# A change to a kernel

A Trainium2 kernel in Tile. Each change is traced through the code before it is run; then its result is given, and at the end why.

## The inputs

From the reference program:

~~~python
D_MODEL = 1024
BATCH = 1
SEQ = 256
DEPTH = 2
DN_HEADS = 4
DN_DK = 128
DN_DV = 128
DN_CONV = 4
DN_CHUNK = 64
DN_WIDTH = DN_HEADS * DN_DV
POOL_WINDOWS = (2, 4, 8, 16)
POOL_GROUP = 128
POOL_WIDTH = POOL_GROUP * len(POOL_WINDOWS)
SA_HEADS = 4
SA_HEAD_DIM = 128
SA_WIDTH = SA_HEADS * SA_HEAD_DIM
IDX_HEADS = 4
IDX_DIM = 64
TOPK_MAX = 256
Q_BLOCK = 128
ROPE_THETA = 10000.0
NORM_EPS = 1e-6
N_BRANCH = 3
BRANCH_WIDTH = 512
SPLIT_SIZES = (DN_WIDTH, DN_WIDTH, DN_WIDTH, DN_WIDTH, DN_HEADS, DN_HEADS,
               POOL_WIDTH, POOL_WIDTH,
               SA_WIDTH, SA_WIDTH, SA_WIDTH, SA_WIDTH, IDX_HEADS * IDX_DIM, IDX_DIM, IDX_HEADS,
               N_BRANCH * D_MODEL)
IN_WIDTH = sum(SPLIT_SIZES)
HEAD_DIM = 64
H_SB = 4
H_FOX = 4
H_MLA = 4
H_DIL = 4
N_HEADS_OUT = H_SB + H_FOX + H_MLA + H_DIL
D_MIX = N_HEADS_OUT * HEAD_DIM
MLA_Q_LORA = 256
MLA_KV_LORA = 128
MLA_NOPE = 64
MLA_ROPE = 32
MLA_V = HEAD_DIM
N_BR = len(DIL_BRANCHES)
N_GROUPS = 4
def setup_inputs(seed=0):
    out = dict(first_inputs(seed))
    for name, value in second_inputs(seed + 1).items():
        if name != "x":
            out[name + "_2"] = value
    return out
def setup_inputs(seed=0):
    import zlib
    import numpy as np
    out = dict(_drawn_inputs(seed))
    spreads = {}
    factors = {'gate_b': 7.077,
     'dn_onorm': 4.514,
     'q_norm': 8.0,
     'k_norm': 8.0,
     'b_forget_2': 8.0,
     'g_cq_2': 8.0,
     'g_ckv_2': 8.0,
     'g_head_2': 5.798,
     'b_group_2': 8.0,
     'b_expert_2': 6.697}
    for name, (base, spread) in spreads.items():
        noise = np.random.default_rng([zlib.crc32(name.encode()), seed]).standard_normal(out[name].shape)
        drawn = base * np.exp(spread * noise) if base else spread * noise
        out[name] = jnp.asarray(drawn.astype(out[name].dtype))
    for name, factor in factors.items():
        out[name] = (out[name] * factor).astype(out[name].dtype)
    return out
~~~

## The kernel

This version passes the check below. Parts that the changes do not touch are left out, as marked.

~~~python
import math
from contextlib import ExitStack, contextmanager
from itertools import chain, cycle
import numpy as np
import concourse.bass as bass
import concourse.tile as tile
from concourse import mybir
F32 = mybir.dt.float32
F32R = mybir.dt.float32r
BF16 = mybir.dt.bfloat16
I32 = mybir.dt.int32
AF = mybir.ActivationFunctionType
OP = mybir.AluOpType
AX = mybir.AxisListType
PSUM = bass.MemoryType.PSUM
T = 256
D = 1024
DEPTH = 2
NEG = -1.0e30
MARK = -3.0e38
SLOTS = 64
NE = 16
ALPHA = (2.0 * DEPTH) ** 0.25
THETA = 10000.0
TOPK = 64
MAGIC = 1597463007.0
AHEAD = 2
ASIDE = ("qc", "kc")
LOG_EXP = "natural_log_exp_and_others"
EXP_TANH = "exp_and_others"
SILU_K = 4
HOLD = 7
HOLD_AT = -1
FULL_A = (1, 5)
LO_G = (1, 3, 5)
WR = 4
WM = 3
WE = 14
WC = 4
RING = 5
OUT_ORDER = (0, 1, 4, 5, 6, 7, 2, 3)
ONE = dict(w4=14, w4s=2, w2=4, w2n=11, w2s=1, w1=14, w1n=13, w1s=3, hi=3, lo=3, j=1)
ONE_P = dict(pd=3, p=2, pn=3)
TWO = dict(w4=18, w4b=5, w2=4, w2a=6, w2b=6, w1=2, w1a=6, w1b=4, wo=4, hi=3, lo=3)
MIX_P = dict(pd=2, p=1, pa=2, pb=3)
MOE_P = dict(p=4, pacc=4)
SLOTS_W = [("w4", 8)] * 18 + [("w4b", 8)] * 5 + [("w2", 4)] * 4 + [("w2b", 4)] * 6 + [("ring", 8)] * RING
SLOTS_1 = [("wo", 8)] * 2 + [("hi", 8), ("lo", 8)] + [("w1", 2)] * 2 + [("w1a", 2)] * 6 + [("w1b", 2)] * 2 + [("w2a", 4)] * 5 + [("x", 8)] * 2
FIRST, SOON = 37, [4, 5, 6, 7]
def _rope(half):
    j = np.arange(half, dtype=np.float32)
    inv = (np.float32(THETA) ** (-(j / np.float32(half)))).astype(np.float32)
    ang = np.arange(T, dtype=np.float32)[:, None] * inv[None, :]
    c, s = np.cos(ang), np.sin(ang)
    lay = lambda a: a.reshape(2, 128, 2 * half).transpose(1, 0, 2).reshape(128, 4 * half)
    return lay(np.concatenate([c, c], 1)), lay(np.concatenate([-s, s], 1))
# ... lines 57 to 113 left out
_FO, _FC, _BO, _BC, _BANDA, _BANDB = _consts()
_PV = {}
_W1 = {}
_W2 = {}
def _lay_t(w):
    k, n = w.shape
    return list(w.reshape(k // 128, 128, n // 128, 128).transpose(2, 1, 0, 3).reshape(n // 128, 128, k))
def _lay_n(w, kk):
    k, n = w.shape
    c = w.reshape(k // 128, 128, n).transpose(1, 0, 2)
    return [c[:, i:i + kk].reshape(128, -1) for i in range(0, k // 128, kk)]
def _pieces(groups, index):
    out = []
    for name, ps in groups:
        index[name] = (len(out), [p.shape[1] for p in ps])
        for p in ps:
            if p.shape[1] < 1024:
                p = np.concatenate([p, np.zeros((128, 1024 - p.shape[1]), p.dtype)], 1)
            out.append(p)
    return np.stack(out)
def _first_pieces(start, n):
    widths = {i0 + j: w for i0, ws in _W1.values() for j, w in enumerate(ws)}
    return [(i, widths[i]) for i in range(start, start + n)]
def arrays(inputs):
    cols = []
    def add(name, a):
        a = np.asarray(a).reshape(-1, 128)
        _PV[name] = (sum(c.shape[0] for c in cols), a.shape[0])
        cols.append(a)
# ... lines 143 to 155 left out
    p1, p2 = [], []
# ... lines 157 to 195 left out
class K:
    def __init__(self, tc, ctx, I, out, stop=None):
        self.tc, self.nc, self.I, self.out, self.stop = tc, tc.nc, I, out, stop
        nc, self.ctx = tc.nc, ctx
        pool = lambda name, bufs, **k: ctx.enter_context(tc.tile_pool(name=name, bufs=bufs, **k))
# ... lines 201 to 205 left out
        const = lambda name, n, dt=F32: self.cp.tile([128, n], dt, name=name)
        self.x = self.xp.tile([128, 2, D], F32, name="x")
        xin = I["x"][0].rearrange("(b p) d -> p b d", p=128)
        nf, nb, nv, nr = _FO["ca"][0], _BO["ident2"][0], _PV["norm_g0"][0], DEPTH * 24
        fc, bc, pv, rv = const("fc", nf), const("bc", nb, BF16), const("pv", nv), const("rv", nr)
        self.first = ctx.enter_context(ExitStack())
        op = self.first.enter_context(tc.tile_pool(name="onec", bufs=1))
        self.sm = self.first.enter_context(tc.tile_pool(name="small1", bufs=2))
        fc1 = op.tile([128, _FC.shape[1] - nf], F32, name="fc1")
        bc1 = op.tile([128, _BC.shape[1] - nb], BF16, name="bc1")
        pv1, rv1 = op.tile([128, I["pv"].shape[1] - nv], F32, name="pv1"), op.tile([128, DEPTH * 264], F32, name="rv1")
# ... lines 217 to 219 left out
        self.last = self.hold = None
        self.warmer = op.tile([128, 512], BF16, name="warmer")
# ... lines 222 to 240 left out
        self.bc = bc
# ... lines 242 to 250 left out
    def phase(self, name, bufs):
        with self.tc.tile_pool(name=name, bufs=1, reuse_waits="tile") as self.wp:
            self.bufs = bufs
            yield
    @contextmanager
    def banks(self, name, bufs):
        with self.tc.tile_pool(name=name, bufs=1, space=PSUM, reuse_waits="tile") as self.pp:
            self.pbufs, self.sub = bufs, ""
            yield
    def _t(self, tag, n, name, shape, dt):
        tag = tag + self.sub if tag + self.sub in self.bufs else tag
        t = self.wp.tile([128, n], dt, name=name, tag=tag, bufs=self.bufs[tag])
        if len(shape) < 2:
            return t
        t = t[:, :math.prod(shape)]
        letters = "abcd"[:len(shape)]
        return t.rearrange("p (%s) -> p %s" % (" ".join(letters), " ".join(letters)),
                           **dict(zip(letters[:-1], shape[:-1])))
    def w4(self, name, *shape, dt=F32):
        return self._t("w4", 1024, name, shape, dt)
    def w2(self, name, *shape, dt=F32):
        return self._t("w2", 512, name, shape, dt)
    def w1(self, name, *shape, dt=F32):
        return self._t("w1", 256, name, shape, dt)
    def big(self, name, n, dt=F32):
        ts = [self.w4(name, 4, T, dt=dt) for _ in range((n + 3) // 4)]
        return [ts[i // 4][:, i % 4] for i in range(n)]
    def s(self, name, *shape, bufs=2, dt=F32):
        return self.sm.tile([128] + list(shape), dt, name=name, bufs=bufs)
    def junk(self, n):
        return self.sm.tile([128, n], BF16, name="junk", tag="junk%d" % n + self.sub, bufs=1)
    def bank(self, tag=None):
        if tag is None:
            tag = "p" + self.sub if "p" + self.sub in self.pbufs else "p"
        return self.pp.tile([128, 512], F32, name=tag, tag=tag, bufs=self.pbufs[tag])
    def dbank(self):
        return self.bank("pd")
    def bank4(self):
        return self.bank().rearrange("p (h n) -> p h n", h=4)
    def mm(self, out, lhsT, rhs, start, stop):
        self.last = self.nc.tensor.matmul(out, lhsT, rhs, start=start, stop=stop, skip_group_check=True)
    def mm3(self, out, lhsT, rhs, start, stop):
        self.mm(out, lhsT[0], rhs[0], start, False)
        self.mm(out, lhsT[0], rhs[1], False, False)
        self.mm(out, lhsT[1], rhs[0], False, stop)
    def warm(self, n, tag=None):
        behind = self.last
        ps = self.bank(tag)[:, :self.warmer.shape[1]]
        for i in range(n):
            self.mm(ps, self.warmer[:, 0:128], self.warmer, True, True)
            if behind is not None:
                self.after(self.last, behind)
    def tr(self, out, in_):
        n = in_.shape[0]
        self.nc.tensor.transpose(out, in_, self.c["ident"][:n, :n])
    def seed(self, out, in_, first):
        self.nc.tensor.matmul(out, in_, self.c["ident"], start=first, stop=False, is_transpose=True,
                              skip_group_check=True)
    def load(self, src, n=1024):
        t = self.ring.tile([128, 1024], F32, name="w", tag="w")
        self.nc.sync.dma_start(t[:, :n], src)
        return t[:, :n]
    def split(self, a, hi, lo, eng=None):
        r = self.nc.scalar.copy(hi, a)
        (eng or self.nc.vector).tensor_tensor(lo, a, hi.bitcast(F32), op=OP.subtract)
        return r
    def piece(self, src, n, name, eng=None):
        w = self.early.pop(0) if self.early else self.load(src, n)
        hi = self.wp.tile([128, 1024], F32R, name="hi", tag="hi", bufs=self.bufs["hi"])[:, :n]
        lo = self.wp.tile([128, 1024], F32R, name="lo", tag="lo", bufs=self.bufs["hi"])[:, :n]
        r = self.split(w, hi, lo, eng or (self.nc.gpsimd if self.ahead > 0 or name in ASIDE else None))
        self.ahead -= 1
        if self.ahead == HOLD_AT and self.hold is not None:
            self.after(r, self.hold)
            self.hold = None
        return hi, lo
    def group(self, blk, l, name):
        if name in self.prepared:
            yield from self.prepared.pop(name)
            return
        i0, ns = (_W1 if blk == 1 else _W2)[name]
        for j, n in enumerate(ns):
            yield self.piece(self.I["p%d" % blk][l, i0 + j, :, :n], n, name)
    def proj_t(self, blk, l, name, act, use, per=1):
        kk = len(act[0])
        i, ps = 0, None
# ... lines 337 to 349 left out
    def proj_n(self, blk, l, name, act, n, use, extra=None):
        kk = len(act[0])
        k, g, ps = 0, 0, None
# ... lines 353 to 370 left out
    def rsqrt(self, dst, a):
        V = self.nc.vector
        sh = list(a.shape)
        t = self.sm.tile(sh, F32, name="rsq_t", tag="rsq_t" + self.sub)
        h = self.sm.tile(sh, F32, name="rsq_h", tag="rsq_h" + self.sub)
        V.tensor_scalar(dst.bitcast(I32), a.bitcast(I32), -0.5, MAGIC, op0=OP.mult, op1=OP.add)
        V.tensor_scalar(h, a, -0.5, None, op0=OP.mult)
        for _ in range(3):
            V.tensor_tensor(t, dst, dst, op=OP.mult)
            V.tensor_tensor(t, t, h, op=OP.mult)
            V.scalar_tensor_tensor(dst, t, 1.5, dst, op0=OP.add, op1=OP.mult)
    def power(self, dst, a, scale, eps):
        A = self.nc.scalar
        A.activation(dst, a, AF.Ln, scale=scale, bias=self.c[eps])
        return A.activation(dst, dst, AF.Exp, scale=-0.5)
    def rstd(self, dst, a, scale, eps):
        self.nc.vector.tensor_scalar(a, a, scale, eps, op0=OP.mult, op1=OP.add)
        self.rsqrt(dst, a)
    def softplus(self, dst, src, shape):
        nc = self.nc
        t = self.s("sp", *shape)
        nc.scalar.activation(t, src, AF.Abs)
        nc.scalar.activation(t, t, AF.Exp, scale=-1.0)
        nc.scalar.activation(t, t, AF.Ln, bias=1.0)
        nc.vector.scalar_tensor_tensor(dst, src, 0.0, t, op0=OP.max, op1=OP.add)
# ... lines 396 to 410 left out
    def after(self, a, b):
        self.tc.add_manual_dep(a.ins, b.ins.name, mybir.DependencyInfo(
            mybir.DependencyClass.NoSync, mybir.DependencyReason.DATA), reason="order")
    def preload(self, table, b):
        r = self.nc.scalar.preload_act_table_set(table)
        self.after(r, b)
        return r
    def transposed(self, src, name, scale=None, bias=None, keep=True, banks=(None,)):
        V, A, G = self.nc.vector, self.nc.scalar, self.nc.gpsimd
# ... lines 420 to 443 left out
    def rope(self, dst, src, cos, sin, half):
        V = self.nc.vector
        n = src.shape[1]
        bc = lambda a: a[:, None, :].to_broadcast([128, n, a.shape[1]])
        t = self.w2("ropet")[:, :n * 2 * half].rearrange("p (n d) -> p n d", n=n)
        V.tensor_tensor(t[:, :, :half], src[:, :, half:], bc(sin[:, :half]), op=OP.mult)
        V.tensor_tensor(t[:, :, half:], src[:, :, :half], bc(sin[:, half:]), op=OP.mult)
        V.tensor_tensor(dst, src, bc(cos), op=OP.mult)
        return t
    def softmax(self, ps, scale, dst):
        V = self.nc.vector
        mx = self.s("mx", 6, bufs=6)
        n = len(ps)
        for i, p in enumerate(ps):
            V.tensor_reduce(mx[:, i:i + 1], p, axis=AX.X, op=OP.max)
        m = mx[:, 0:1]
        if n == 2:
            V.tensor_tensor(m, m, mx[:, 1:2], op=OP.max)
        if isinstance(scale, float):
            V.tensor_scalar(mx[:, 2:3], m, -scale, None, op0=OP.mult)
        else:
            V.tensor_scalar(mx[:, 2:3], m, scale, -1.0, op0=OP.mult, op1=OP.mult)
        o = 0
        for i, p in enumerate(ps):
            w = p.shape[1]
            self.nc.scalar.activation(dst[:, o:o + w], p, AF.Exp, bias=mx[:, 2:3], scale=scale,
                                      accum_out=mx[:, 3 + i:4 + i])
            o += w
        if n == 2:
            V.tensor_tensor(mx[:, 3:4], mx[:, 3:4], mx[:, 4:5], op=OP.add)
        V.reciprocal(mx[:, 5:6], mx[:, 3:4])
        V.tensor_scalar(dst, dst, mx[:, 5:6], None, op0=OP.mult)
    def square(self, tb, hf, vector=False):
        if vector:
            a = self.x[:, tb, hf * 512:(hf + 1) * 512]
            self.nc.vector.scalar_tensor_tensor(self._t("j", 512, "junk", (), BF16), a, 1.0, a, op0=OP.mult, op1=OP.mult,
                                                accum_out=self.squares[:, hf, tb:tb + 1])
            return
        self.nc.scalar.activation(self._t("j", 512, "junk", (), BF16), self.x[:, tb, hf * 512:(hf + 1) * 512], AF.Square,
                                  accum_out=self.squares[:, hf, tb:tb + 1])
    def layer1(self, l):
        nc, I, c, b = self.nc, self.I, self.c, self.b
        V, A = nc.vector, nc.scalar
# ... lines 487 to 489 left out
        bank, bank4, w1, w2, w4, s = self.bank, self.bank4, self.w1, self.w2, self.w4, self.s
        tok = lambda i: slice(i * 128, (i + 1) * 128)
# ... lines 492 to 520 left out
        _, hT = self.transposed(h, "hT", pv["norm_g"], keep=False, banks=("p", "pn", "pd"))
        self.ahead = AHEAD if l else 2
        pt = lambda name, use, **k: self.proj_t(1, l, name, hT, use, **k)
# ... lines 524 to 543 left out
        def conv(g, i, ps):
            y = z[g][:, i]
            tap = lambda j: cw[:, j * 12 + g * 4 + i:j * 12 + g * 4 + i + 1]
            A.activation(y, ps, AF.Copy, scale=tap(3))
            for j in (2, 1, 0):
                d = 3 - j
                V.scalar_tensor_tensor(y[:, d:], ps[:, :T - d], tap(j), y[:, d:], op0=OP.mult, op1=OP.add)
        def silu2(dst, src, t):
            r = A.activation(t, src, AF.Tanh, scale=0.5)
            V.scalar_tensor_tensor(dst, t, 1.0, src, op0=OP.add, op1=OP.mult)
            return r
# ... lines 555 to 573 left out
        ps = bank()
# ... lines 575 to 594 left out
        self.after(A.activation(lk, sk, AF.Ln, bias=c["4e-6"]), table)
# ... lines 596 to 599 left out
        br, nkb, sv = s("br", 2, 4), s("nkb", 4), s("sv", 2, 4)
        V.tensor_tensor(br, beta, rk, op=OP.mult)
# ... lines 602 to 608 left out
        LT, LQ, AT, TT, TN = [], [], [], [], []
        for ch in range(2):
# ... lines 611 to 622 left out
            L = t4("L")
# ... lines 624 to 648 left out
        ps = bank()
# ... lines 650 to 654 left out
        def pairs(ps, lhsT, rhs):
            for h in range(4):
                for o in (up, down):
                    self.mm(ps[o, h], lhsT[o, h], rhs[o, h], True, True)
# ... lines 659 to 696 left out
        v0, S1, wT, v1, qs = t4("v0"), t4("S1"), t4("wT"), t4("v1"), t4("qs")
        ps = bank4()
# ... lines 699 to 701 left out
        ps = bank4()
# ... lines 703 to 705 left out
        ps = bank4()
# ... lines 707 to 709 left out
        ps = bank4()
# ... lines 711 to 714 left out
        ps = bank4()
# ... lines 716 to 719 left out
        on = [t4("on0"), t4("on1")]
# ... lines 721 to 764 left out
        for qb in range(2):
            S = 128 * (qb + 1)
# ... lines 767 to 781 left out
            V.tensor_tensor(sc[:, tok(qb)], sc[:, tok(qb)], b["causal"], op=OP.add)
# ... lines 783 to 799 left out
        for g in range(4):
# ... lines 801 to 803 left out
            A.activation(pls[g], ps[:, :T], AF.Copy, scale=hps[:, g:g + 1])
        zb = w4("zb", 4, T)
        pt("zb", lambda i, ps: silu2(zb[:, i], ps, w1("sz")))
        for g, t in enumerate(pls):
            V.tensor_tensor(t, t, zb[:, g], op=OP.mult)
            self.split(t, ob[0][:, g], ob[1][:, g])
# ... lines 810 to 814 left out
        def gates(n):
            gt[n] = self.big("gt", 8)
            def use(j, ps):
                r = A.activation(gt[n][j], ps, AF.Tanh, scale=0.5, bias=hgb[:, n * 8 + j:n * 8 + j + 1])
                if n == 0 and j == 7:
                    self.preload(LOG_EXP, r)
            pt("g%d" % n, use)
        def branch(n, br, last):
            act = ([br[0][:, j] for j in range(4)], [br[1][:, j] for j in range(4)])
            def use(i, ps):
                if n == 1:
                    V.scalar_tensor_tensor(mg[i], gt[n][i], 1.0, ps, op0=OP.add, op1=OP.mult)
                    return
                t = w1("mt")
                V.scalar_tensor_tensor(t, gt[n][i], 1.0, ps, op0=OP.add, op1=OP.mult)
                V.tensor_tensor(mg[i], mg[i], t, op=OP.add)
                if last:
                    self.split(mg[i], mgs[0][i], mgs[1][i])
            self.proj_t(1, l, "b%d" % n, act, use, per=2)
        gates(1)
        branch(1, ob, False)
        zc = w4("zc", 4, T)
        pt("zc", lambda i, ps: silu2(zc[:, i], ps, w1("sz")))
        gates(2)
        sel = []
        for qb in range(2):
# ... lines 841 to 845 left out
            mk = self.wp.tile([128, T], BF16, name="mk", tag="mk", bufs=2)
# ... lines 847 to 850 left out
        self.sub = "s"
        oc = (w4("och", 4, T, dt=F32R), w4("ocl", 4, T, dt=F32R))
        for h in range(4):
            pT = w2("pT")
            pst = bank()
            for qb in range(2):
                S = 128 * (qb + 1)
                ps = bank("pn")
                self.mm(ps[:, :S], sT["q"][:, h, tok(qb)], sT["k"][:, h, :S], True, False)
                self.mm(ps[:, :S], b["identb"], sel[qb][:, :S], False, True)
                p = w1("p")
                self.softmax([ps[:, :S]], rr["q"][:, qb, h:h + 1], p[:, :S])
                for j in range(qb + 1):
                    o = j * 256 + (qb - j) * 128
                    self.tr(pst[:, o:o + 128], p[:, tok(j)])
            A.copy(pT[:, :384], pst[:, :384])
            ps = bank()
            self.mm(ps[:, 0:256], vn[:, 0, tok(h)], pT[:, 0:256], True, False)
# ... lines 869 to 872 left out
        self.sub = ""
        za = w4("za", 4, T)
        pt("za", lambda i, ps: silu2(za[:, i], ps, w1("sz")))
        oa = (w4("oah", 4, T, dt=F32R), w4("oal", 4, T, dt=F32R))
        for ch in range(2):
            ps = bank4()
            for h in range(4):
                self.tr(ps[:, h], on[ch][:, h])
            t = w2("oat", 4, 128)
            V.scalar_tensor_tensor(t, ps, pv["dn_onorm"], za[:, :, tok(ch)], op0=OP.mult, op1=OP.mult)
            self.split(t, oa[0][:, :, tok(ch)], oa[1][:, :, tok(ch)])
# ... lines 884 to 887 left out
        def use(hf, tb, ps):
            cs = slice(hf * 512, (hf + 1) * 512)
            V.scalar_tensor_tensor(x[:, tb, cs], ps, 0.5, x[:, tb, cs], op0=OP.mult, op1=OP.add)
            if l + 1 < DEPTH:
                self.square(tb, hf)
        self.squares = s("ss", 2, 2)
        self.proj_n(1, l, "out", mgs, 512, use)
    def layer2(self, l, xT, xs):
        nc, I, c, b = self.nc, self.I, self.c, self.b
        V, A = nc.vector, nc.scalar
        pv = {k[:-3]: v for k, v in self.pv.items() if k.endswith("_2" + str(l))}
        rv = self.rv[l]
        bank, bank4, w1, w2, w4, s = self.bank, self.bank4, self.w1, self.w2, self.w4, self.s
        half = lambda h: slice((h % 2) * 64, (h % 2) * 64 + 64)
        tok = lambda i: slice(i * 128, (i + 1) * 128)
        pt = lambda name, use, **k: self.proj_t(2, l, name, xs, use, **k)
        pn = lambda name, n, use: self.proj_n(2, l, name, xs, n, use)
        gh = pv["g_head"]
        act = {}
        def pv_pair(g, parts):
            ps = bank()
            for i, both in enumerate(zip(*parts)):
                for j, (v, p, q0) in enumerate(both):
                    self.mm(ps[j * 64:j * 64 + 64, q0:T], v, p, i == 0, i == len(parts[j]) - 1)
            sq, o = w1("hsq"), w1("ho")
            A.activation(sq, ps[:, :T], AF.Square)
            V.tensor_copy(o, ps[:, :T])
            ps = bank()[:, :T]
            self.mm(ps, c["bdones"], sq, True, True)
            A.activation(sq, ps, AF.Ln, scale=ALPHA ** 2 / 64, bias=c["head"])
            A.activation(sq, sq, AF.Exp, scale=-0.5)
            V.scalar_tensor_tensor(o, o, gh[:, g:g + 1], sq, op0=OP.mult, op1=OP.mult)
            if g % 2 == 0:
                act[g] = self._t("wo", 1024, "og", (2, 2, T), F32R)
                act[g + 1] = act[g][:, 1]
                act[g] = act[g][:, 0]
            hi, lo = act[g][:, 0], act[g][:, 1]
            self.split(o, hi, lo)
            act[g] = (hi, lo)
        def heads(scale, logits, nbr=1):
            pts = []
            for j in range(2):
                pt_ = (w4("pt2")[:, :768], w2("pt1")[:, :384]) if nbr == 3 else (w2("pt")[:, :384],)
                at = lambda br: pt_[br // 2][:, (br % 2) * 384:(br % 2) * 384 + 384]
                for qb in range(2):
                    S = 128 * (qb + 1)
                    p = (w4 if nbr == 3 else w1)("p")[:, :nbr * S]
                    parts, o = [], 0
                    for n in ((2, 1) if nbr == 3 else (1,)):
                        ps = bank()[:, :n * S]
                        for i in range(n):
                            logits(j, qb, ps[:, i * S:i * S + S], o + i)
                        parts.append(ps)
                        o += n
                    self.softmax(parts, scale, p)
                    for br in range(nbr):
                        pst = bank()
                        for i in range(qb + 1):
                            self.tr(pst[:, tok(i)], p[:, br * S + i * 128:br * S + i * 128 + 128])
                        if qb:
                            A.copy(at(br)[:, 128:384], pst[:, 0:256])
                        else:
                            A.copy(at(br)[:, 0:128], pst[:, 0:128])
                pts.append([at(br) for br in range(nbr)])
            return pts
        def weigh(g, pts, values):
            parts = []
            for j in range(2):
                lst = []
                for br, p in enumerate(pts[j]):
                    lst.append((values(j, 0, br), p[:, 0:256], 0))
                    lst.append((values(j, 1, br), p[:, 256:384], 128))
                parts.append(lst)
            pv_pair(g, parts)
        def attend(g, scale, logits, values):
            weigh(g, heads(scale, logits), values)
        wr = self.load(I["wr"][l].rearrange("p k n -> p (k n)"), 160).rearrange("p (k n) -> p k n", k=8)
        gw, bw, sums = s("gw", 8, 20, bufs=1), w1("rbw")[:, :160].rearrange("p (k n) -> p k n", k=8), s("rsum", 2, 20, bufs=1)
        for i, (w, n) in enumerate(((gw, "ln1_g"), (bw, "ln1_b"))):
            V.tensor_tensor(w, wr, pv[n][:, :, None].to_broadcast([128, 8, 20]), op=OP.mult)
            V.tensor_reduce(sums[:, i], w.rearrange("p k n -> p n k"), axis=AX.X, op=OP.add)
        sbqk = w4("sbqk", 4, T)
        pt("sbqk", lambda i, ps: A.activation(sbqk[:, i], ps, AF.Copy, scale=0.125) if i < 2
           else V.tensor_copy(sbqk[:, i], ps))
        self.sub = "a"
        es = []
        for hp in range(2):
            for h in (2 * hp, 2 * hp + 1):
                q, k = sbqk[half(h), hp], sbqk[half(h), 2 + hp]
                ps = bank()
                self.mm(ps[:, 0:256], k[:, tok(0)], q, True, False)
                self.mm(ps[:, 256:384], k[:, tok(1)], q[:, tok(1)], False, False)
                z = ps[:, 0:384]
                a, e = w2("sba")[:, :384], w2("sbe")[:, :384]
                A.activation(a, z, AF.Abs)
                A.activation(a, a, AF.Exp, scale=-1.0)
                A.activation(a, a, AF.Ln, bias=1.0)
                V.scalar_tensor_tensor(a, z, 0.0, a, op0=OP.max, op1=OP.add)
                for o in (0, 256):
                    V.tensor_tensor(a[:, o:o + 128], a[:, o:o + 128], c["striu"], op=OP.mult)
                self.mm(ps[:, 0:256], c["ntril"], a[:, 0:256], False, False)
                self.mm(ps[:, 128:256], c["nones"], a[:, 256:384], False, False)
                self.mm(ps[:, 256:384], c["ntril"], a[:, 256:384], False, False)
                for o in (0, 256):
                    self.mm(ps[:, o:o + 128], b["identb"], b["sb_t"], False, o == 256)
                A.activation(e, z, AF.Exp)
                es.append(e)
        self.sub = ""
        vv = w4("vv", 2, 512)
        pn("vv", 512, lambda g, tb, ps: A.copy(vv[:, tb], ps))
        self.sub = "a"
        for hp in range(2):
            pv_pair(hp, [[(vv[:, 0, h * 64:h * 64 + 64], es[h][:, 0:256], 0),
                          (vv[:, 1, h * 64:h * 64 + 64], es[h][:, 256:384], 128)] for h in (2 * hp, 2 * hp + 1)])
        self.sub = ""
        s2, rr, lf = s("ls2", 2, 2), s("lrr", 2, 2), s("lf", 2, 4)
        kr = s("kr", 2, 32, bufs=1)
        latT = w4("latT", 3, T)
        def use_mla(g, tb, ps):
            lat = w2("lat")
            A.copy(lat[:, :384], ps[:, 0:384])
            V.tensor_tensor(lf[:, tb], ps[:, 416:420], rv["b_forget"], op=OP.add)
            t = self.rope(kr[:, tb:tb + 1], ps[:, None, 384:416], c["cm"][:, tb * 32:tb * 32 + 32],
                          c["sm"][:, tb * 32:tb * 32 + 32], 16)
            V.tensor_tensor(kr[:, tb:tb + 1], kr[:, tb:tb + 1], t, op=OP.add)
            A.activation(w1("junk"), lat[:, 0:256], AF.Square, accum_out=s2[:, 0, tb:tb + 1])
            A.activation(w1("junk")[:, :128], lat[:, 256:384], AF.Square, accum_out=s2[:, 1, tb:tb + 1])
            p2 = bank()
            for i in range(3):
                self.tr(p2[:, tok(i)], lat[:, tok(i)])
            for i in range(3):
                g_ = pv["g_cq"][:, i:i + 1] if i < 2 else pv["g_ckv"]
                A.activation(latT[:, i, tok(tb)], p2[:, tok(i)], AF.Copy, scale=g_)
        pn("mla", 420, use_mla)
        V.tensor_scalar(s2[:, 0], s2[:, 0], 0.5, None, op0=OP.mult)
# ... lines 1023 to 1025 left out
        ps = bank()
        self.mm(ps[:, 0:40], c["ones"], sums.rearrange("p a n -> p (a n)"), True, True)
        V.tensor_copy(cs, ps[:, 0:20])
        V.tensor_tensor(cb, ps[:, 20:40], rv["b_route"], op=OP.add)
        self.sub = "b"
        wuq = self.load(I["w_uq_2"][l].rearrange("(k p) n -> p k n", p=128), 768).rearrange("p (k n) -> p k n", k=2)
        wkv = self.load(I["w_ukv_2"][l], 512)
        mq, mk, mv = w4("mq", 4, T), w4("mk", 4, T), w2("mv", 2, 256)
        for tb in range(2):
            ps = bank()
            for k in range(2):
                self.mm(ps[:, :384], latT[:, k, tok(tb)], wuq[:, k], k == 0, k == 1)
            q = w2("mqn")[:, :384].rearrange("p (h n) -> p h n", h=4)
            A.activation(q, ps[:, :384].rearrange("p (h n) -> p h n", h=4), AF.Copy, scale=rr[:, 0, tb:tb + 1])
            cm, sm = c["cm"][:, tb * 32:tb * 32 + 32], c["sm"][:, tb * 32:tb * 32 + 32]
# ... lines 1041 to 1045 left out
            p4 = ps.rearrange("p (h n) -> p h n", h=4)
            kf = w2("mkn")[:, :384].rearrange("p (h n) -> p h n", h=4)
            A.activation(kf[:, :, 0:64], p4[:, :, 0:64], AF.Copy, scale=rr[:, 1, tb:tb + 1])
            V.tensor_scalar(mv[:, tb].rearrange("p (h n) -> p h n", h=4), p4[:, :, 64:128], rr[:, 1, tb:tb + 1],
                            None, op0=OP.mult)
            V.tensor_copy(kf[:, :, 64:96], kr[:, tb:tb + 1].to_broadcast([128, 4, 32]))
            for src, dst in ((q, mq), (kf, mk)):
                p2 = bank4()
                for h in range(4):
                    self.tr(p2[0:96, h], src[:, h])
                A.copy(dst[0:96, :, tok(tb)], p2[0:96])
        for hp in range(2):
            def logits(j, qb, ps, br):
                h = 2 * hp + j
                self.mm(ps, mq[0:96, h, tok(qb)], mk[0:96, h, :128 * (qb + 1)], True, False)
                self.mm(ps[:, tok(qb)], b["identb"], b["causal"], False, True)
            attend(4 + hp, 96.0 ** -0.5, logits, lambda j, i, br: mv[:, i, (2 * hp + j) * 64:(2 * hp + j) * 64 + 64])
        self.sub = ""
        dT = [w4("dqT", 4, T), w4("dqkT", 4, T), w4("dkT", 4, T)]
        dv = [self.x[:, 0], self.x[:, 1]]
        def use_d(i):
            def f(g, tb, ps):
                if i < 3:
                    d, src = w2("droped", 8, 64), w2("dsrc", 8, 64)
                    A.copy(src, ps.rearrange("p (h n) -> p h n", h=8))
                    t = self.rope(d, src, c["ci"][:, tb * 64:tb * 64 + 64],
                                  c["si"][:, tb * 64:tb * 64 + 64], 32)
                    V.tensor_tensor(d, d, t, op=OP.add)
                    p2 = bank4()
                    for j in range(4):
                        self.tr(p2[:, j], d[:, 2 * j:2 * j + 2].rearrange("p a n -> p (a n)"))
                    A.copy(dT[i][:, :, tok(tb)], p2)
                else:
                    o = (i - 3) * 512
                    A.copy(dv[tb][:, o:o + ps.shape[1]], ps)
            return f
        rot = lambda m: dT[m // 4][:, m % 4]
        for i in range(3):
            pn("d%d" % i, 512, use_d(i))
        pts = []
        self.sub = "b"
        for hp in range(2):
            def logits(j, qb, ps, br):
                m = br * 2 + hp
                self.mm(ps, rot(m)[half(j), tok(qb)], rot(6 + m)[half(j), :128 * (qb + 1)], br in (0, 2), False)
                dm = b["dil%d" % br]
                self.mm(ps, b["identb"], dm[:, 128:384] if qb else dm[:, 0:128], False, br > 0)
            pts.append(heads(0.125, logits, 3))
        self.sub = ""
        fqk = w4("fqk", 4, T)
        pt("fqk", lambda i, ps: A.activation(fqk[:, i], ps, AF.Copy, scale=0.125) if i < 2
           else V.tensor_copy(fqk[:, i], ps))
        self.sub = "a"
        t = s("lst", 2, 4)
        V.tensor_scalar(lf, lf, -1.0, None, op0=OP.mult)
        self.softplus(t, lf, [2, 4])
        V.tensor_scalar(lf, t, -1.0, None, op0=OP.mult)
        for hp in range(2):
            uf = []
            for j in range(2):
                h = 2 * hp + j
                u = w1("uf")
                for ch in range(2):
                    V.tensor_scalar(u[:, tok(ch)], c["triu"], lf[:, ch, h:h + 1], None, op0=OP.mult)
                uf.append(u)
            def logits(j, qb, ps, br):
                h = 2 * hp + j
                self.mm(ps, fqk[half(h), hp, tok(qb)], fqk[half(h), 2 + hp, :128 * (qb + 1)], True, False)
                if qb:
                    self.mm(ps[:, 0:128], lf[:, 0, h:h + 1].to_broadcast([128, 128]), c["stril"], False, False)
                    self.mm(ps[:, 0:128], uf[j][:, tok(1)], c["ones"], False, False)
                self.mm(ps[:, tok(qb)], uf[j][:, tok(qb)], c["stril"], False, False)
                self.mm(ps[:, tok(qb)], b["identb"], b["causal"], False, True)
            attend(2 + hp, 1.0, logits, lambda j, i, br: vv[:, i, 256 + (2 * hp + j) * 64:256 + (2 * hp + j) * 64 + 64])
        self.sub = ""
        for i in (3, 4):
            pn("d%d" % i, 512 if i < 4 else 256, use_d(i))
        self.sub = "b"
        for hp in range(2):
            def values(j, i, br):
                o = br * 256 + (2 * hp + j) * 64
                return dv[i][:, o:o + 64]
            weigh(6 + hp, pts[hp], values)
        self.sub = ""
        po = [[self.bank(t) for _ in range(2)] for t in ("pd", "pb")]
# ... lines 1131 to 1137 left out
        def turn(hf, tb):
            ps = bank("pa").rearrange("p (k n) -> p k n", k=4)
            for k in range(4):
                self.tr(ps[:, k], x[tb][:, tok(hf * 4 + k)])
            (A.copy if tb else V.tensor_copy)(zT[hf][tb], ps)
        for i in range(0, 8, 2):
            for hf in range(2):
# ... lines 1145 to 1147 left out
                for tb in range(2):
# ... lines 1149 to 1151 left out
                    if i == 6:
                        A.copy(x[tb][:, hf * 512:(hf + 1) * 512], po[hf][tb])
                        if hf == 1:
                            turn(0, tb)
# ... lines 1156 to 1158 left out
        for tb in range(2):
            for k in range(8):
                self.mm(pl[:, tb * 120:tb * 120 + 120], zT[k // 4][tb][:, k % 4],
                        gw[:, k, None, :].to_broadcast([128, 6, 20]), k + tb == 0, k == 7)
        self.warm(WR, "pb")
        lg, sh = s("elg", 2, 20, bufs=1), s("esh", 2, 20, bufs=1)
# ... lines 1165 to 1169 left out
        A.activation(x[0], x[0], AF.Identity, scale=r[:, 0:1], bias=nm[:, 0:1])
        nc.gpsimd.tensor_scalar(x[1], x[1], r[:, 1:2], nm[:, 1:2], op0=OP.mult, op1=OP.add)
        return lg
    def stats(self, src):
        V = self.nc.vector
        st, mv, r, nm = self.s("bst", 2, 2, 6), self.s("bmv", 2, 2), self.s("brs", 2), self.s("bnm", 2)
        for i in range(2):
            for tb in range(2):
                V.bn_stats(st[:, tb, i], src[i][tb])
        for tb in range(2):
            V.bn_aggr(mv[:, tb], st[:, tb])
        self.power(r, mv[:, :, 1], 1.0, "norm")
        V.scalar_tensor_tensor(nm, mv[:, :, 0], -1.0, r, op0=OP.mult, op1=OP.mult)
        return mv[:, :, 0], r, nm
    def moe(self, l, zh, lg):
        tc, nc, I, c, b = self.tc, self.nc, self.I, self.c, self.b
        V, A_ = nc.vector, nc.scalar
        pv = {k[:-3]: v for k, v in self.pv.items() if k.endswith("_2" + str(l))}
        bank, w1, w2, w4 = self.bank, self.w1, self.w2, self.w4
        tok = lambda i: slice(i * 128, (i + 1) * 128)
        sm = lambda name, *sh: self.s("e" + name, *sh, bufs=1)
        blocks = []
# ... lines 1192 to 1198 left out
        def stream():
            at_x = iter(range(2))
            for i in order:
                done = 0
                while done < 8:
# ... lines 1204 to 1206 left out
                    elif tag == "ring":
                        t = self.ring.tile([128, 1024], F32, name="w", tag="w")
                    else:
                        t = self.wp.tile([128, n * 128], F32, name="w", tag=tag, bufs=self.bufs[tag])
# ... lines 1211 to 1219 left out
        for _ in range(FIRST + len(SOON)):
            next(todo)
        turns = iter(range(len(blocks)))
        def weights():
            i = next(turns)
            while not have[i]:
                next(todo)
            return [[(o % 4 * 128, t) for o, t in have[i] if o // 4 == k] for k in range(2)]
        part = lambda name, tag, *sh: self._t(tag, 1024, name, sh, F32R)
        zs = [(part("zsh", "hi"), part("zsl", "lo")) for _ in range(2)]
        for tb in range(2):
            last = A_.copy(zs[tb][0], zh[tb])
        self.preload(EXP_TANH, last)
        lo = lambda k, tb, eng: eng.tensor_tensor(zs[tb][1][:, k * 256:k * 256 + 256], zh[tb][:, k * 256:k * 256 + 256],
                                                  zs[tb][0][:, k * 256:k * 256 + 256].bitcast(F32), op=OP.subtract)
# ... lines 1235 to 1239 left out
        for i in range(4):
            for k in range(2):
                for tb in range(2):
                    self.tr(x1b[i][:, k, tok(tb)], zh[tb][:, tok(i * 2 + k)])
        g, e = lg[:, :, 0:4], lg[:, :, 4:20]
        bc = lambda a, n: a[:, :, None].to_broadcast([128, 2, n])
# ... lines 1246 to 1260 left out
        A = self.sm.tile([128, 2, 16], BF16, name="eA", bufs=1)
        V.tensor_scalar(A, mr, MARK, None, op0=OP.is_equal)
# ... lines 1263 to 1270 left out
        def one_hot(e0):
            Ds = [self._t("w1b", 256, "D", (4, SLOTS), F32R) for _ in range(2)]
            for tb in range(2):
                r = V.tensor_tensor(Ds[tb], c["slot"][:, None, :].to_broadcast([128, 4, SLOTS]),
                                pa[:, tb, e0:e0 + 4, None].to_broadcast([128, 4, SLOTS]), op=OP.is_equal)
            Db = self.sm.tile([128, 2, 4, SLOTS], BF16, name="eDb", bufs=2)
            for tb in range(2):
                nc.gpsimd.tensor_copy(Db[:, tb], Ds[tb].bitcast(F32))
            return Ds, Db, r
# ... lines 1280 to 1282 left out
        for _ in range(2):
# ... lines 1284 to 1286 left out
        def gates():
# ... lines 1288 to 1291 left out
            G3 = self.sm.tile([128, 2, 16, 3], BF16, name="eG3", bufs=1)
# ... lines 1293 to 1310 left out
        def x1_half(hf):
            for i in range(2):
                for k in range(2):
                    j = hf * 4 + i * 2 + k
                    self.affine(k, x1t[i][:, k], x1b[hf * 2 + i][:, k], pv["ln1_g"][:, j:j + 1], pv["ln1_b"][:, j:j + 1])
        def seeds(hf):
            for tb in range(2):
                acc[tb][hf] = bank("pacc")
                for k in range(4):
                    self.seed(acc[tb][hf][:, tok(k)], x1t[k // 2][:, k % 2, tok(tb)], k == 0)
        def gather(ks, Ds, xg):
            for k in ks:
                if k % 2 == 0:
                    both = bank()
                ps = both[:, k % 2 * 256:k % 2 * 256 + 256]
                for tb in range(2):
                    self.mm(ps, zs[tb][0][:, tok(k)], Ds[tb], tb + k % 2 == 0, False)
                    self.mm(ps, zs[tb][1][:, tok(k)], Ds[tb], False, tb == 1)
            for k in ks:
                self.affine(k, xg[k], both[:, k % 2 * 256:k % 2 * 256 + 256], pv["ln1_g"][:, k:k + 1], pv["ln1_b"][:, k:k + 1])
        def into_slots(e, after):
            sl = slice(e % 4 * SLOTS, (e % 4 + 1) * SLOTS)
            ps = bank()
            for k in range(8):
                for j, part in enumerate(weights()):
                    for o, w in part:
                        self.mm(ps[j * 64:j * 64 + 64, o:o + w.shape[1]], xg[k][:, sl], w, k == 0, k == 7)
                for f in after.get(k, ()):
                    f()
            a = w2("a")
            A_.copy(a, ps)
            mid.append(a)
        def silu(a):
            ps = bank().rearrange("p (f n) -> p f n", f=4)
            for f in range(4):
                self.tr(ps[:, f], a[:, tok(f)])
            t, h = w1("t", 4, 64), w1("hTe", 4, 64)
            r = A_.activation(t, ps[:, :, 0:64], AF.Tanh, scale=0.5)
            V.scalar_tensor_tensor(t, t, 1.0, ps[:, :, 0:64], op0=OP.add, op1=OP.mult)
            V.tensor_tensor(h, t, ps[:, :, 64:128], op=OP.mult)
            return h, r
# ... lines 1352 to 1359 left out
                self.nc.tensor.transpose(gb[:, tok(tb)], pair(tb), b["identb"])
# ... lines 1361 to 1381 left out
        def add(e, hfs=(0, 1), behind=True):
            _, gT, _, ys = pairs[e]
            behind = self.last if behind else None
            for hf in hfs:
                yh, yl = ys[hf]
                for tb in range(2):
                    for i, y in enumerate((yh, yl)):
                        self.mm(acc[tb][hf], gT[:, tok(tb)], y, False, i == 1 and e + 2 == NE)
                        if behind is not None:
                            self.after(self.last, behind)
# ... lines 1392 to 1445 left out
        def centred(hf, tb):
            return V.scalar_tensor_tensor(zh[tb][:, cut(hf)], acc[tb][hf], mean[:, tb:tb + 1], rows[0][:, cut(hf)],
                                          op0=OP.subtract, op1=OP.mult)
        before = [centred(hf, 0) for hf in range(2)][-1]
# ... lines 1450 to 1458 left out
    def row(self, name, i):
        t = self._t("hi", 1024, "row", (), F32)
        a = self.I[name]
        self.nc.sync.dma_start(t, bass.AP(tensor=a.tensor, offset=a.offset + i * D, ap=[[0, 128], [1, D]]))
        return t
    def overflow(self, l, cnt, G2, zs, pv, sums):
        tc, nc, I = self.tc, self.nc, self.I
        V = nc.vector
        mx = self.sm.tile([128, 1], F32, name="mxc", bufs=1)
        mi = self.sm.tile([128, 1], I32, name="mxi", bufs=1)
# ... lines 1469 to 1474 left out
        g = self.sm.tile([128, 2, 1], F32, name="ovg", bufs=1)
# ... lines 1476 to 1479 left out
        ps = self.bank().rearrange("p (a n) -> p a n", a=2)
# ... lines 1481 to 1510 left out
    def run(self):
# ... lines 1512 to 1521 left out
        self.sm = self.ctx.enter_context(tc.tile_pool(name="small", bufs=2))
        tok = [x[:, 0], x[:, 1]]
# ... lines 1524 to 1540 left out
    def chunks(self, name):
        ts = [self._t("wo", 1024, name, (4, T), F32) for _ in range(2)]
        return [ts[i // 4][:, i % 4] for i in range(8)]
    def chan(self, src, dst, scale, bias):
        for c in range(8):
            ps = self.bank()[:, :T]
            for tb in range(2):
                for i, a in enumerate(src[tb]):
                    self.seed(ps[:, tb * 128:(tb + 1) * 128], a[:, c * 128:(c + 1) * 128], i + tb == 0)
            self.affine(c, dst[c], ps, scale[:, c:c + 1], bias[:, c:c + 1])
        return dst
    def untranspose(self, xT, fin):
        y = [self.w4("y0"), self.w4("y1")]
        for tb in range(2):
            for hf in range(2):
                ps = self.bank()
                for k in range(4):
                    self.tr(ps[:, k * 128:(k + 1) * 128], xT[hf * 4 + k][:, tb * 128:(tb + 1) * 128])
                (self.nc.scalar.copy if hf else self.nc.vector.tensor_copy)(y[tb][:, hf * 512:(hf + 1) * 512], ps)
        fin(y)
def kernel(**inputs):
# ... lines 1562 to 1566 left out
    for name, a in host.items():
        aps[name] = nc.dram_tensor("in_" + name, a.shape, mybir.dt.from_np(a.dtype), kind="ExternalInput").ap()
    out = nc.dram_tensor("out_0", (1, T, D), F32, kind="ExternalOutput").ap()
# ... lines 1570 to 1574 left out
~~~

## The check

Each version is built for the chip and then run in the instruction-level simulator with its race detector on. The run must end, and the outputs must be finite and agree with the reference within bounds. A version can fail by a data race, a semaphore race, a deadlock, NaN or inf, wrong values, a read of memory that it has not written, or a refusal by the build. The simulator fills memory that was never written with NaN and refuses most reads of bytes that still belong to an earlier tile. Tile gives a tile its slot at its first write; tiles of one tag take their slots in the order in which the code first writes them, while other ready work may be reordered; a deadlock over slots is found when the kernel is built.

## Change 1, to the kernel above

~~~diff
--- before.py
+++ after.py
@@ -924,32 +924,30 @@
             hi, lo = act[g][:, 0], act[g][:, 1]
             self.split(o, hi, lo)
             act[g] = (hi, lo)
-        def heads(scale, logits, nbr=1):
-            pts = []
-            for j in range(2):
-                pt_ = (w4("pt2")[:, :768], w2("pt1")[:, :384]) if nbr == 3 else (w2("pt")[:, :384],)
-                at = lambda br: pt_[br // 2][:, (br % 2) * 384:(br % 2) * 384 + 384]
+        def heads(scale, logits, nbr=1, pair=None):
+            pts = [(w4("pt2")[:, :768], w2("pt1")[:, :384]) if nbr == 3 else (w2("pt")[:, :384],) for _ in range(2)]
+            at = lambda j, br: pts[j][br // 2][:, (br % 2) * 384:(br % 2) * 384 + 384]
+            def rest(j, qb, parts):
+                S = 128 * (qb + 1)
+                p = (w4 if nbr == 3 else w1)("p")[:, :nbr * S]
+                self.softmax(parts, scale, p)
+                for br in range(nbr):
+                    pst = bank()
+                    for i in range(qb + 1):
+                        self.tr(pst[:, tok(i)], p[:, br * S + i * 128:br * S + i * 128 + 128])
+                    if qb:
+                        A.copy(at(j, br)[:, 128:384], pst[:, 0:256])
+                    else:
+                        A.copy(at(j, br)[:, 0:128], pst[:, 0:128])
+            if pair:
                 for qb in range(2):
-                    S = 128 * (qb + 1)
-                    p = (w4 if nbr == 3 else w1)("p")[:, :nbr * S]
-                    parts, o = [], 0
-                    for n in ((2, 1) if nbr == 3 else (1,)):
-                        ps = bank()[:, :n * S]
-                        for i in range(n):
-                            logits(j, qb, ps[:, i * S:i * S + S], o + i)
-                        parts.append(ps)
-                        o += n
-                    self.softmax(parts, scale, p)
-                    for br in range(nbr):
-                        pst = bank()
-                        for i in range(qb + 1):
-                            self.tr(pst[:, tok(i)], p[:, br * S + i * 128:br * S + i * 128 + 128])
-                        if qb:
-                            A.copy(at(br)[:, 128:384], pst[:, 0:256])
-                        else:
-                            A.copy(at(br)[:, 0:128], pst[:, 0:128])
-                pts.append([at(br) for br in range(nbr)])
-            return pts
+                    for j, parts in enumerate(pair(qb)):
+                        rest(j, qb, parts)
+            else:
+                for j in range(2):
+                    for qb in range(2):
+                        rest(j, qb, logits(j, qb))
+            return [[at(j, br) for br in range(nbr)] for j in range(2)]
         def weigh(g, pts, values):
             parts = []
             for j in range(2):
@@ -959,8 +957,8 @@
                     lst.append((values(j, 1, br), p[:, 256:384], 128))
                 parts.append(lst)
             pv_pair(g, parts)
-        def attend(g, scale, logits, values):
-            weigh(g, heads(scale, logits), values)
+        def attend(g, scale, values, logits=None, pair=None):
+            weigh(g, heads(scale, logits, pair=pair), values)
         wr = self.load(I["wr"][l].rearrange("p k n -> p (k n)"), 160).rearrange("p (k n) -> p k n", k=8)
         gw, bw, sums = s("gw", 8, 20, bufs=1), w1("rbw")[:, :160].rearrange("p (k n) -> p k n", k=8), s("rsum", 2, 20, bufs=1)
         for i, (w, n) in enumerate(((gw, "ln1_g"), (bw, "ln1_b"))):
@@ -972,11 +970,11 @@
         self.sub = "a"
         es = []
         for hp in range(2):
-            for h in (2 * hp, 2 * hp + 1):
-                q, k = sbqk[half(h), hp], sbqk[half(h), 2 + hp]
-                ps = bank()
-                self.mm(ps[:, 0:256], k[:, tok(0)], q, True, False)
-                self.mm(ps[:, 256:384], k[:, tok(1)], q[:, tok(1)], False, False)
+            both = [bank() for _ in range(2)]
+            for ks, o, qs in ((tok(0), slice(0, 256), slice(0, 256)), (tok(1), slice(256, 384), tok(1))):
+                for ps, h in zip(both, (2 * hp, 2 * hp + 1)):
+                    self.mm(ps[:, o], sbqk[half(h), 2 + hp, ks], sbqk[half(h), hp, qs], o.start == 0, False)
+            for ps in both:
                 z = ps[:, 0:384]
                 a, e = w2("sba")[:, :384], w2("sbe")[:, :384]
                 A.activation(a, z, AF.Abs)
@@ -1055,11 +1053,12 @@
                     self.tr(p2[0:96, h], src[:, h])
                 A.copy(dst[0:96, :, tok(tb)], p2[0:96])
         for hp in range(2):
-            def logits(j, qb, ps, br):
-                h = 2 * hp + j
+            def logits(j, qb):
+                h, ps = 2 * hp + j, bank()[:, :128 * (qb + 1)]
                 self.mm(ps, mq[0:96, h, tok(qb)], mk[0:96, h, :128 * (qb + 1)], True, False)
                 self.mm(ps[:, tok(qb)], b["identb"], b["causal"], False, True)
-            attend(4 + hp, 96.0 ** -0.5, logits, lambda j, i, br: mv[:, i, (2 * hp + j) * 64:(2 * hp + j) * 64 + 64])
+                return [ps]
+            attend(4 + hp, 96.0 ** -0.5, lambda j, i, br: mv[:, i, (2 * hp + j) * 64:(2 * hp + j) * 64 + 64], logits)
         self.sub = ""
         dT = [w4("dqT", 4, T), w4("dqkT", 4, T), w4("dkT", 4, T)]
         dv = [self.x[:, 0], self.x[:, 1]]
@@ -1085,12 +1084,31 @@
         pts = []
         self.sub = "b"
         for hp in range(2):
-            def logits(j, qb, ps, br):
-                m = br * 2 + hp
-                self.mm(ps, rot(m)[half(j), tok(qb)], rot(6 + m)[half(j), :128 * (qb + 1)], br in (0, 2), False)
-                dm = b["dil%d" % br]
-                self.mm(ps, b["identb"], dm[:, 128:384] if qb else dm[:, 0:128], False, br > 0)
-            pts.append(heads(0.125, logits, 3))
+            def pair(qb):
+                S = 128 * (qb + 1)
+                one = lambda j, br, ps, start: self.mm(ps, rot(br * 2 + hp)[half(j), tok(qb)],
+                                                       rot(6 + br * 2 + hp)[half(j), :S], start, False)
+                mask = lambda ps, m: self.mm(ps, b["identb"], m, False, True)
+                m3 = self.bc[:, _BO["dil0"][0]:_BO["dil0"][0] + 1152].rearrange("p (b n) -> p b n", b=3)
+                p0, p1 = bank(), bank()
+                if qb == 0:
+                    for br in range(3):
+                        for j, ps in enumerate((p0, p1)):
+                            one(j, br, ps[:, br * S:br * S + S], br == 0)
+                    for ps in (p0, p1):
+                        mask(ps[:, :384], m3[:, :, 0:128])
+                    return [p0[:, :384]], [p1[:, :384]]
+                p2 = bank()
+                at = lambda j, br: (p2, j * S) if br == 2 else ((p0, p1)[j], br * S)
+                for a, o in zip((0, 1, 2), (2, 0, 1)):
+                    for j, br in ((0, a), (1, o)):
+                        ps, at_ = at(j, br)
+                        one(j, br, ps[:, at_:at_ + S], br == 0 or (j, br) == (1, 2))
+                for ps in (p0, p1):
+                    mask(ps, m3[:, 0:2, 128:384])
+                mask(p2, m3[:, 2, None, 128:384].to_broadcast([128, 2, 256]))
+                return [p0, p2[:, :S]], [p1, p2[:, S:]]
+            pts.append(heads(0.125, None, 3, pair))
         self.sub = ""
         fqk = w4("fqk", 4, T)
         pt("fqk", lambda i, ps: A.activation(fqk[:, i], ps, AF.Copy, scale=0.125) if i < 2
@@ -1108,15 +1126,19 @@
                 for ch in range(2):
                     V.tensor_scalar(u[:, tok(ch)], c["triu"], lf[:, ch, h:h + 1], None, op0=OP.mult)
                 uf.append(u)
-            def logits(j, qb, ps, br):
-                h = 2 * hp + j
-                self.mm(ps, fqk[half(h), hp, tok(qb)], fqk[half(h), 2 + hp, :128 * (qb + 1)], True, False)
-                if qb:
-                    self.mm(ps[:, 0:128], lf[:, 0, h:h + 1].to_broadcast([128, 128]), c["stril"], False, False)
-                    self.mm(ps[:, 0:128], uf[j][:, tok(1)], c["ones"], False, False)
-                self.mm(ps[:, tok(qb)], uf[j][:, tok(qb)], c["stril"], False, False)
-                self.mm(ps[:, tok(qb)], b["identb"], b["causal"], False, True)
-            attend(2 + hp, 1.0, logits, lambda j, i, br: vv[:, i, 256 + (2 * hp + j) * 64:256 + (2 * hp + j) * 64 + 64])
+            def pair(qb):
+                both = [bank()[:, :128 * (qb + 1)] for _ in range(2)]
+                for j, ps in enumerate(both):
+                    self.mm(ps, fqk[half(j), hp, tok(qb)], fqk[half(j), 2 + hp, :128 * (qb + 1)], True, False)
+                for j, ps in enumerate(both):
+                    h = 2 * hp + j
+                    if qb:
+                        self.mm(ps[:, 0:128], lf[:, 0, h:h + 1].to_broadcast([128, 128]), c["stril"], False, False)
+                        self.mm(ps[:, 0:128], uf[j][:, tok(1)], c["ones"], False, False)
+                    self.mm(ps[:, tok(qb)], uf[j][:, tok(qb)], c["stril"], False, False)
+                    self.mm(ps[:, tok(qb)], b["identb"], b["causal"], False, True)
+                return [[ps] for ps in both]
+            attend(2 + hp, 1.0, lambda j, i, br: vv[:, i, 256 + (2 * hp + j) * 64:256 + (2 * hp + j) * 64 + 64], pair=pair)
         self.sub = ""
         for i in (3, 4):
             pn("d%d" % i, 512 if i < 4 else 256, use_d(i))
~~~

### Trace

1. The hunks, in order.
- `heads`: both heads' `pts` tiles are declared up front. `rest` holds softmax, transposes and copies. With `pair`, the order becomes qb outer, j inner. It touches tags w4b/w2b/w1b, w2a/w1a and PSUM pa/pb.
- `attend`: new signature.
- SB block: two `bank()` tiles (tag pa), matmuls interleaved over the two heads.
- MLA `logits`: takes its own bank (pb) and returns `[ps]`.
- Dilated `pair`: banks p0, p1, p2 (pb), new start flags, masks read from `self.bc` as `m3`.
- FOX `pair`: two banks (pa), `half(h)` becomes `half(j)`.

2. Slot counts. `MIX_P = dict(pd=2, p=1, pa=2, pb=3)` and `TWO` gives `w4b=5, w2a=6, w2b=6, w1a=6, w1b=4`. The lines in `run` that open these pools are left out. `bank()` uses `"p" + self.sub`, so sub "a" has 2 banks and sub "b" has 3. The total of 2+1+2+3 = 8 matches the chip's eight banks.

3. SB block, sub "a", hp=0. `both` takes both pa slots. First trip: `ps[:, 0:256]`, lhsT `sbqk[half(h), 2, 0:128]`, rhs `sbqk[half(h), 0, 0:256]`, start true. Second trip: `ps[:, 256:384]`, keys 128:256, queries 128:256, start false. The first start cleared the bits of the whole bank, so these columns are overwritten. Heads 0 and 1 use partitions 0:64 and 64:128, which are different row tiles, and they write different banks. The body takes no further bank, so both are freed after `A.activation(e, z, AF.Exp)` and hp=1 reuses them. w2a holds a, e, a, e, a, e (six tiles), and the seventh request finds the first `a` released. The values are unchanged.

4. MLA, sub "b". `logits` writes one bank, `rest` one more, then `pv_pair` two in turn. A logits bank is dead once softmax has read it, so three slots are enough. `attend(..., values, logits)` binds by position to `values, logits`, and `heads(scale, logits, pair=None)` takes the else branch. w2b: `mv` is live throughout, plus two `pt` tiles, which is three of 6.

5. FOX, sub "a", two banks. `both` fills both pa slots (A for j=0, B for j=1). Does `rest(0, qb)` stall on `pst = bank()`? `pst` needs A released. A's accessors are its matmuls and the softmax of j=0, all written before the transpose, and none of them waits for a pa slot. `pst` then takes A's slot, and `A.copy` frees it. `rest(1, qb)` reads B, and its `pst` takes a free slot. For qb=1 the new pair waits for the two `pst` copies only. `half` uses `h % 2`, and (2·hp+j) % 2 = j, so the slices are equal. Each bank has exactly one start, on its first matmul, which covers all S columns.

6. Dilated, qb=0, S=128. p0 and p1 take two pb slots. br=0 writes columns 0:128 with start, and br=1 and br=2 write 128:256 and 256:384 onto cleared bits. The mask matmul adds 3×128 = 384 columns, within the 512 limit, onto set bits. Softmax gets one part of width 384, where it used to get 256+128. The max and the sum cover the same elements, and `p` holds branch br at br·S, as `rest` reads it. Six `pst` tiles follow, and the first has the third slot free.

7. Dilated, qb=1, S=256. The zip gives (a,o) = (0,2), (1,0), (2,1). The matmuls, in order:
- (0,0) to p0[0:256], start.
- (1,2) to p2[256:512], start.
- (0,1) to p0[256:512], no start, overwrite.
- (1,0) to p1[0:256], start.
- (0,2) to p2[0:256], no start.
- (1,1) to p1[256:512], no start.

Each bank's first write has the start and no second start follows. The Trainium skill, "PSUM — Partial Sum Buffer", states that the start clears the bits of the whole bank on the quadrants written. M=128 here, so p2[0:256] is overwritten, not added to. The masks add 2×256 columns to p0 and p1 (dil0, dil1) and dil2 twice to p2 through a step-0 dimension. The return gives j=0 `[p0, p2[:, :256]]` and j=1 `[p1, p2[:, 256:]]`, matching `at`.

8. Row tiles sharing a bank. p2 is written by (1,2) from rows 64:128 and by (0,2) from rows 0:64. The same skill page states that two TensorE writes from different row tiles of one tiling mode into one bank and quadrant collide when nothing synchronises them, and Tile gives two TensorE instructions queue order only. Which instructions lie between them? (0,1) uses rows 0:64 and (1,0) uses rows 64:128. The Trainium skill, "TensorE: Matmul & The Clock Gate", states that matmuls start and end in program order and overlap when row groups differ. (1,0) occupies the same rows as (1,2) and so follows it through the array, and (0,2) starts after (1,0) has started. On the chip the two writes to p2 are thus kept apart by the rotation `(2, 0, 1)`, provided the order is kept. Adjacent matmuls always name different banks: p0, p2, p0, p1, p2, p1. No semaphore lies between the two p2 writes, so whether the race detector accepts that spacing cannot be read from the printed lines. This stays a possible conflict.

9. PSUM slots at qb=1. All three pb slots are held. `rest(0,1)` needs `pst`. Softmax j=0 finishes reading p0, which frees one slot, and the three `pst` tiles cycle through it while p1 and p2 wait. Softmax j=1 needs only a w4b `p` tile and `mx` (bufs=6), so it does not depend on a bank. Reads of p2 by VectorE and ScalarE fall on one tile, where Tile serialises same-bank pairs of engines. The bank chain has an exit at every link.

10. w4b count, limit 5. `mq` and `mk` are dead after MLA. hp=0: p(0,0), pt2(j0), p(1,0), pt2(j1), then p(0,1) and p(1,1), while earlier `p` tiles die after their transposes. hp=1 starts with two pt2 tiles live until `weigh(6 + hp, ...)`. Then p, pt2 (third), p, pt2 (fourth), where the first `p` is dead. At qb=1 four pt2 tiles are live and one slot remains: p(0,1) takes it, and p(1,1) waits for the transposes of p(0,1), which need only the freed p0 slot. In w2b, four pt1 tiles fit in 6, and FOX in between uses sub "a" tags. Both totals hold.

11. `m3` reads `self.bc` from `_BO["dil0"][0]` over 1152 = 3×384 columns. The old reads `dm[:, 128:384]` show that each mask is at least 384 wide. `_consts` and the filling of `bc` are left out, so the printed lines do not show that dil0, dil1 and dil2 are adjacent and lie before `ident2`. `self.bc = bc` is in the passing code, `bc` is BF16 like `identb`, and the operand is a three-dimensional SBUF pattern whose partitions come from dim 0.

12. `pts` layout. At qb=0 the copy fills columns 0:128, and at qb=1 columns 128:384. All 384 columns are written before `weigh` reads 0:256 and 256:384. `at(j, br)` takes j as an argument, so no closure binds late.

13. Weighing. No fault is certain: the starts, slot counts and layouts close on printed lines. Two risks remain. One is the shared bank p2, written from two row tiles, closed on the chip by the line `for a, o in zip((0, 1, 2), (2, 0, 1))`, which puts two matmuls between the writes. The other is the unprinted layout behind `m3`. The forecast is a pass, with a bank conflict on p2 as the likeliest failure otherwise.

Verdict before the run: it passes the check (chance of passing: 72 in 100).

### Result

The version failed with a data race.

~~~text
PsumBankConflict: PSUM bank conflict (core 0): PE WRITE(pb_8866) and the earlier PE WRITE(pb_8866) both use PSUM bank 6, partitions 0-31, and nothing orders them: the earlier instruction is PE instruction #5176 and engine PE is only synchronized with PE instructions through #5172. PSUM collision: two Tensor Engine matmuls from different row tiles (stationary operands at SBUF partitions 64 and 0, tiling mode 64x128) write the same PSUM bank quadrant (partitions 0-127 and 0-127) without ordering. The PE array runs different row tiles of one tiling mode concurrently; on trn2 this is NRT error 1004 (PSUM_COLLISION) at 4 or more fp32 columns per matmul and silently wrong sums at 1-2 columns.
Prior Instruction I-8868 :  PE Matmult wait:S[Activation_49]>=734 out=[dt.float32@pb_8866_set+256:[[512, 128], [1, 256]]] in=[dt.float32@dkT_8511_set+66048:[[1024, 64], [1, 256]], dt.float32@dqkT_8510_set+65664:[[1024, 64], [1, 128]]] start_tensor_calc=True stop_tensor_calc=False tile_size=(64, 128) tile_position=(64, 0) 
Current Instruction I-8871 :  PE Matmult out=[dt.float32@pb_8866_set:[[512, 128], [1, 256]]] in=[dt.float32@dkT_8511_set+512:[[1024, 64], [1, 256]], dt.float32@dqkT_8510_set+128:[[1024, 64], [1, 128]]] start_tensor_calc=False stop_tensor_calc=False tile_size=(64, 128) tile_position=(0, 0) 
~~~

## Trying a fix

Step 8 found this conflict: current I-8871 is (0,2), rows 0:64, writing `pb_8866`, which is p2; prior I-8868 is (1,2), rows 64:128, PE #5176. PE was synchronized only through #5172. Rotation is no ordering; each head needs its own bank, and `bank("p")` supplies one.

~~~diff
--- before.py
+++ after.py
@@ -1099,14 +1099,15 @@
                         mask(ps[:, :384], m3[:, :, 0:128])
                     return [p0[:, :384]], [p1[:, :384]]
-                p2 = bank()
-                at = lambda j, br: (p2, j * S) if br == 2 else ((p0, p1)[j], br * S)
+                p2, p3 = bank(), bank("p")
+                at = lambda j, br: ((p2, p3)[j], 0) if br == 2 else ((p0, p1)[j], br * S)
                 for a, o in zip((0, 1, 2), (2, 0, 1)):
                     for j, br in ((0, a), (1, o)):
                         ps, at_ = at(j, br)
-                        one(j, br, ps[:, at_:at_ + S], br == 0 or (j, br) == (1, 2))
+                        one(j, br, ps[:, at_:at_ + S], br != 1)
                 for ps in (p0, p1):
                     mask(ps, m3[:, 0:2, 128:384])
-                mask(p2, m3[:, 2, None, 128:384].to_broadcast([128, 2, 256]))
-                return [p0, p2[:, :S]], [p1, p2[:, S:]]
+                for ps in (p2, p3):
+                    mask(ps[:, :S], m3[:, 2, 128:384])
+                return [p0, p2[:, :S]], [p1, p3[:, :S]]
             pts.append(heads(0.125, None, 3, pair))
         self.sub = ""
~~~

Every bank in the dilated pair now takes 64-row matmuls from one head only, and each has one start, on its first write. The pb count stays at three. The single p slot is free once earlier transposes are copied out, and softmax of j=1 releases it without needing another p tile, so no slot cycle is seen. The unprinted adjacency of dil0, dil1 and dil2 behind `m3` remains the main risk. Chance of passing: 87 in 100.

The patched version passed the check.

The pass confirms that `bank("p")` removes the shared bank and that three `pb` slots plus one `p` slot suffice; the patched version was not run on a chip. The outputs agree, so the reads through `m3` hold too. The patch cures the fault and keeps the interleaving. It gives up the packing of both third branches into one bank and the single mask matmul over both. A bank for each head is one cure and not the only one: a wait between the two `p2` writes would also order them.

## Why change 1 failed

The rule is in the message: matmuls from different row tiles of one tiling mode run concurrently, so two of them writing one bank quadrant need ordering. Disjoint columns do not help. The Trainium skill, "PSUM — Partial Sum Buffer", agrees and leaves that synchronisation to software. Before the change, `heads` took fresh banks inside the `j` loop, so no tile there took 64-row matmuls from both halves.

The trace in hindsight. Step 8 named the right pair and the rule, then argued it away: "On the chip the two writes to p2 are thus kept apart by the rotation `(2, 0, 1)`". It assumed that two matmuls issued in between amount to ordering. Program order of starts and ends does not show that (1,2) has finished writing before (0,2) begins. The step's own "No semaphore lies between the two p2 writes", with `half(j)` and `(p2, j * S)`, already met the condition of the rule.

Step 13 then called the risk "closed on the chip by the line" with the zip; that line sets only the order of issue. The second risk, the layout behind `m3`, was no fault: the patched version keeps `m3` and passes.

To carry over. When a change packs outputs into a shared PSUM bank, list the start partition of each matmul's operands per bank. Two row tiles of one tiling mode must not write the same bank quadrant without a wait or an explicit drain between them, and separate banks avoid the pair; disjoint columns and other matmuls issued in between do not count as ordering.
